# A change to a kernel

A Trainium2 kernel in Tile. Each change is traced through the code before it is run; then its result is given, and at the end why.

## The inputs

From the reference program:

~~~python
D_MODEL = 2048
BATCH = 1
SEQ = 256
DEPTH = 1
MEM_LEN = 256
EPS = 1e-6
SG_CHUNK = 128
SG_GROUPS = 8
SG_WIDTH = D_MODEL // 2
SG_GROUP_DIM = SG_WIDTH // SG_GROUPS
GLA_HEADS = 4
GLA_DK = D_MODEL // 2
GLA_DV = D_MODEL
GLA_HEAD_K = GLA_DK // GLA_HEADS
GLA_HEAD_V = GLA_DV // GLA_HEADS
GLA_GATE_RANK = 16
GLA_TAU = 16.0
GLA_CHUNK = 64
GLA_LOG_DECAY_MIN = -1.0
XA_HEADS = 4
XA_HEAD_DIM = 128
XA_WIDTH = XA_HEADS * XA_HEAD_DIM
D_FF = 5632
CONV_WIDTH = 3
IN_SPLITS = (2 * SG_WIDTH, GLA_DK, GLA_DK, GLA_DV, GLA_DV, GLA_GATE_RANK, D_MODEL, D_MODEL)
N_IN = 2 * SG_WIDTH + 2 * GLA_DK + 2 * GLA_DV + GLA_GATE_RANK + 2 * D_MODEL
kernel_name = 'hybrid_sgmlp_gla_xattn_convffn_block'
_drawn_inputs = setup_inputs
def setup_inputs(seed: int = 0) -> dict:
    key = jax.random.key(seed)
    ks = jax.random.split(key, 32)
    f32 = jnp.float32
    def nrm(k, shape, scale):
        return jax.random.normal(k, shape, f32) * scale
    def gain(k, shape):
        return 1.0 + 0.1 * jax.random.normal(k, shape, f32)
    L, D = DEPTH, D_MODEL
    return {
        'x': nrm(ks[0], (BATCH, SEQ, D), 1.0),
        'mem': nrm(ks[1], (BATCH, MEM_LEN, D), 1.0),
        'pre_norm_mix': gain(ks[2], (L, D)),
        'w_in': nrm(ks[3], (L, D, N_IN), D ** -0.5),
        'sg_ln_g': gain(ks[4], (L, SG_WIDTH)),
        'sg_ln_b': nrm(ks[5], (L, SG_WIDTH), 0.02),
        'sg_w': nrm(ks[6], (L, SG_GROUPS, SG_CHUNK, SG_CHUNK), SG_CHUNK ** -0.5),
        'sg_b': gain(ks[7], (L, SG_GROUPS, SG_CHUNK)),
        'gla_w_gate2': nrm(ks[8], (L, GLA_GATE_RANK, GLA_DK), GLA_GATE_RANK ** -0.5),
        'gla_b_gate': nrm(ks[9], (L, GLA_DK), 0.1),
        'gla_norm_g': gain(ks[10], (L, GLA_HEAD_V)),
        'w_proj_a': nrm(ks[11], (L, SG_WIDTH, D), SG_WIDTH ** -0.5),
        'w_proj_b': nrm(ks[12], (L, GLA_DV, D), GLA_DV ** -0.5),
        'w_out': nrm(ks[13], (L, D, D), D ** -0.5),
        'post_norm_mix': gain(ks[14], (L, D)),
        'pre_norm_xa': gain(ks[15], (L, D)),
        'mem_norm_g': gain(ks[16], (L, D)),
        'xa_wq': nrm(ks[17], (L, D, XA_WIDTH), D ** -0.5),
        'xa_wk': nrm(ks[18], (L, D, XA_WIDTH), D ** -0.5),
        'xa_wv': nrm(ks[19], (L, D, XA_WIDTH), D ** -0.5),
        'xa_wo': nrm(ks[20], (L, XA_WIDTH, D), XA_WIDTH ** -0.5),
        'post_norm_xa': gain(ks[21], (L, D)),
        'pre_norm_ffn': gain(ks[22], (L, D)),
        'ffn_w_up': nrm(ks[23], (L, D, 2 * D_FF), D ** -0.5),
        'ffn_conv_w': nrm(ks[24], (L, CONV_WIDTH, 2 * D_FF), CONV_WIDTH ** -0.5),
        'ffn_conv_b': nrm(ks[25], (L, 2 * D_FF), 0.02),
        'ffn_w_down': nrm(ks[26], (L, D_FF, D), D_FF ** -0.5),
        'post_norm_ffn': gain(ks[27], (L, D)),
    }
def setup_inputs(seed=0):
    import zlib
    import numpy as np
    out = dict(_drawn_inputs(seed))
    spreads = {}
    factors = {'sg_ln_b': 7.495, 'gla_b_gate': 2.765, 'ffn_conv_b': 4.082}
    for name, (base, spread) in spreads.items():
        noise = np.random.default_rng([zlib.crc32(name.encode()), seed]).standard_normal(out[name].shape)
        drawn = base * np.exp(spread * noise) if base else spread * noise
        out[name] = __import__('jax').numpy.asarray(drawn.astype(out[name].dtype))
    for name, factor in factors.items():
        out[name] = (out[name] * factor).astype(out[name].dtype)
    return out
~~~

## The kernel

This version passes the check below. Parts that the changes do not touch are left out, as marked.

~~~python
# ... lines 1 to 5 stand in the diff
from concourse import mybir
from concourse._compat import with_exitstack
F32 = mybir.dt.float32
F32R = mybir.dt.float32r
AF = mybir.ActivationFunctionType
ALU = mybir.AluOpType
AX = mybir.AxisListType
P = 128
S = 256
NT = S // P
D = 2048
KD = D // P
SGW = 1024
SGG = 8
H = 4
DK = 1024
DV = 2048
HV = DV // H
XW = 512
FF = 5632
KF = FF // P
NJ = 2 * KF
EPS = 1e-6
UW = 2048
HW = 1024
C_MIX, C_XA, C_MEM, C_FFN = 0, KD, 2 * KD, 3 * KD
C_CB = 4 * KD
C_CW = C_CB + NJ
C_SGB = C_CW + 3 * NJ
N_COLS = C_SGB + SGG
K_ID, K_M0, K_M1 = 0, P, 3 * P
N_CONST = 5 * P
@with_exitstack
def block_kernel(ctx: ExitStack, tc: tile.TileContext, a, out):
    nc = tc.nc
    def pool(stack, name, bufs=1, space=None, side=None):
        kw = {"space": space} if space is not None else {}
        if side is not None:
            kw["side"] = side
        return stack.enter_context(tc.tile_pool(name=name, bufs=bufs, **kw))
    const = pool(ctx, "const")
    wpool = pool(ctx, "wpool")
    psum = pool(ctx, "psum", 1, bass.MemoryType.PSUM)
    stat = pool(ctx, "stat", 4)
    cols = const.tile([P, N_COLS], F32, name="cols")
    kst = const.tile([P, N_CONST], F32, name="kst")
    neg_half = const.tile([P, 2], F32, name="neg_half")
    ones = const.tile([P, P], F32, name="ones")
    nc.gpsimd.memset(neg_half, -0.5)
    nc.gpsimd.memset(ones, 1.0)
    ident = kst[:, K_ID:K_ID + P]
    def mm_psum(name):
# ... lines 58 to 66 stand in the diff
    def load_raw(src):
        raw = wpool.tile([P, UW], F32, tag="raw", bufs=3, name="raw")
        nc.sync.dma_start(out=raw, in_=src)
        return [raw[:, i * HW:(i + 1) * HW] for i in range(UW // HW)]
    def pieces(w, n, nu):
        for u in range(nu):
            for half in load_raw(w[n, u]):
                yield split_half(half)
    def tok_mm(ps, xT, k, t, wh, wl, first, last):
        xh = xT[:, k, 0, t * P:(t + 1) * P]
        xl = xT[:, k, 1, t * P:(t + 1) * P]
        nc.tensor.matmul(ps, xh, wh, start=first, stop=False)
        nc.tensor.matmul(ps, xl, wh, start=False, stop=False)
        nc.tensor.matmul(ps, xh, wl, start=False, stop=last)
    def tok_block(w, n, xT, K, name, srcs=None):
        ps = [mm_psum(f"{name}_{n}_{t}") for t in range(NT)]
        kp = HW // 512
        for i, (hi, lo) in enumerate(srcs if srcs is not None else pieces(w, n, K * 512 // UW)):
            for kk in range(kp):
                k = i * kp + kk
# ... lines 87 to 92 stand in the diff
        for kk in range(kp):
            k = i * kp + kk
            c = slice(kk * P, (kk + 1) * P)
            big = (ps, hi[:, c], xT[:, k, :, :])
            small = (ps[:, S:2 * S], lo[:, c], xT[:, k, 0, :])
            if k < KD - 1:
                nc.tensor.matmul(*big, start=k == 0, stop=False)
                nc.tensor.matmul(*small, start=False, stop=False)
            else:
                nc.tensor.matmul(*small, start=False, stop=False)
                nc.tensor.matmul(*big, start=False, stop=True)
    def feat_block(w, j, xT, name):
# ... lines 105 to 117 stand in the diff
        nc.vector.tensor_scalar(out=ms, in0=ss, scalar1=scale, scalar2=EPS, op0=ALU.mult, op1=ALU.add)
        r = stat.tile([P, 1], F32, tag="rs", name=f"rs_{name}") if out_ is None else out_
        nc.gpsimd.tensor_tensor(out=r, in0=ms, in1=neg_half[:, 0:1], op=ALU.pow)
        return r
    def row_rstd(xs, p, name, junk_of=None):
        rs = []
        for t in range(NT):
# ... lines 125 to 132 stand in the diff
            rs.append(rstd_of(ss, 1.0 / D, f"{name}_{t}", r))
        return rs
    def row_bcast(rs, dst, name):
        tp = aux_psum(f"rb_{name}")
        for t in range(NT):
            dg = stat.tile([P, P], F32, tag="dg", bufs=2, name=f"dg_{name}_{t}")
            nc.vector.tensor_scalar_mul(dg, ident, rs[t])
            nc.tensor.matmul(tp[:, t * P:(t + 1) * P], ones, dg, start=True, stop=True)
        nc.scalar.copy(out=dst, in_=tp[:, 0:S])
    def split_psum(dst_hi, dst_lo, src, scale=None):
        if scale is None:
            nc.scalar.copy(out=dst_hi, in_=src)
            nc.vector.tensor_tensor(out=dst_lo, in0=src, in1=dst_hi.bitcast(F32), op=ALU.subtract)
        else:
# ... lines 147 to 164 stand in the diff
            nc.tensor.transpose(tp[:, i * P:(i + 1) * P], src[:, i * P:(i + 1) * P], ident)
        tv = tp.rearrange("p (k c) -> p k c", k=4)
        split_psum(dst[:, k0:k0 + 4, 0, t * P:(t + 1) * P], dst[:, k0:k0 + 4, 1, t * P:(t + 1) * P], tv)
    def load_tok(src, p, tag, name, bufs=2):
        ts = []
        for t in range(NT):
            x = p.tile([P, D], F32, tag=tag, bufs=bufs, name=f"{name}_{t}")
            nc.sync.dma_start(out=x, in_=src[t * P:(t + 1) * P, :])
            ts.append(x)
        return ts
    def bcast(p, src, n, tag, name):
# ... lines 176 to 219 stand in the diff
        hT = mp.tile([P, KD, NT, S], F32R, name="hT")
        yaT = mp.tile([P, SGW // P, NT, S], F32R, name="yaT")
        gl = mix.enter_context(ExitStack())
        ep = pool(gl, "gexp", side="right")
        E1 = ep.tile([P, 8, 4, P], F32, name="E1")
        EK = ep.tile([P, 8, 2, P], F32, name="EK")
        rbc = ep.tile([P, S], F32, name="rbc")
# ... lines 227 to 323 stand in the diff
                    nc.scalar.activation(out=la, in_=la, func=AF.Ln, bias=1.0)
                for i, (la, mn) in enumerate(zip(las, mns)):
                    nc.vector.tensor_tensor(out=la, in0=mn, in1=la, op=ALU.subtract)
                    nc.vector.tensor_scalar(out=la, in0=la, scalar1=1.0 / 16.0, scalar2=-1.0,
# ... lines 328 to 369 stand in the diff
                for fi in range(2):
                    f = 2 * h + fi
                    for which, w, T in (("k", a["w_k"], KT), ("q", a["w_q"], QT)):
                        sc = 1.0 if which == "k" else 1.0 / 16.0
                        ps = feat_block(w, f, hT, which)
                        tq = qp.tile([P, S], F32, tag="tq", bufs=2, name="tq")
# ... lines 376 to 378 left out
                        e = EK[:, f, :, :] if which == "k" else E1[:, f, 0:4:2, :]
                        nc.vector.tensor_tensor(
                            out=T[:, fi, 0:S].rearrange("p (a c) -> p a c", a=2),
                            in0=tq.rearrange("p (a c) -> p a c", a=2), in1=e, op=ALU.mult)
                        if which == "k":
# ... lines 384 to 402 stand in the diff
        with ExitStack() as st:
            gp = pool(st, "gla", side="right")
            for h in range(H):
                vps = tok_block(a["w_v"], h, hT, KD, "v")
# ... lines 407 to 412 left out
                for t in range(NT):
# ... lines 414 to 420 left out
                    for i, (l, r) in enumerate(mms):
                        nc.tensor.matmul(ops, l, r, start=i == 0, stop=i == len(mms) - 1)
                    yb = gp.tile([P, HV], F32, tag="yb", bufs=3, name=f"yb_{h}_{t}")
                    ss = stat.tile([P, 1], F32, tag="ss", name=f"sso_{h}_{t}")
# ... lines 425 to 431 stand in the diff
            sp = pool(st, "mg", side="right")
            for n in range(4):
                acc = [None] * NT
                for wm, wp, yT, K in ((a["w_ma"], a["w_pa"], yaT, SGW // P), (a["w_mb"], a["w_pb"], ybT, KD)):
                    ps = tok_block(wm, n, hT, KD, "m")
                    sgs = []
                    for t in range(NT):
                        sg = sp.tile([P, 512], F32, tag="sgm", bufs=3, name=f"sgm_{n}_{t}")
                        nc.scalar.activation(out=sg, in_=ps[t], func=AF.Sigmoid, scale=rs[t])
                        sgs.append(sg)
                    ps = tok_block(wp, n, yT, K, "p")
                    for t in range(NT):
                        pr = sp.tile([P, 512], F32, tag="pr", bufs=5, name=f"pr_{n}_{t}")
                        nc.vector.tensor_tensor(out=pr, in0=ps[t], in1=sgs[t], op=ALU.mult)
                        if acc[t] is None:
# ... lines 447 to 486 stand in the diff
            nc.vector.tensor_scalar_mul(rsc, rx[t], 128 ** -0.5)
            for h2 in range(2):
                sps = aux_psum(f"sc_{t}_{h2}")
                for i in range(2):
# ... lines 491 to 499 left out
                for i in range(2):
                    nc.scalar.activation(out=pn[:, i, :], in_=sv[:, i, :], func=AF.Exp, scale=rsc,
                                         bias=mx[:, i:i + 1], accum_out=sm[:, i:i + 1])
                ri = stat.tile([P, 2], F32, tag="ri", name="ri")
                nc.vector.reciprocal(out=ri, in_=sm)
# ... lines 505 to 514 stand in the diff
                for t in range(NT):
                    nc.tensor.transpose(tp[:, (m * NT + t) * P:(m * NT + t + 1) * P],
                                        pns[t * 2 + h // 2][:, h % 2, m * P:(m + 1) * P], ident)
            pT = xp.tile([P, NT, S], F32, tag="pT", bufs=2, name=f"pT_{h}")
            nc.vector.tensor_copy(out=pT, in_=tp.rearrange("p (m s) -> p m s", m=2))
            ops = aux_psum(f"xo_{h}")
            for m in range(NT):
# ... lines 522 to 537 stand in the diff
                nc.gpsimd.memset(hd[:, 0:2], 0.0)
                nc.scalar.copy(out=hd[:, 2:], in_=ps[:, S:2 * S])
                nc.vector.tensor_tensor(out=hd[:, 2:], in0=ps[:, 0:S], in1=hd[:, 2:], op=ALU.add)
                nc.vector.tensor_tensor(out=hd[:, 2:], in0=hd[:, 2:], in1=rb3, op=ALU.mult)
                w0 = C_CW + 3 * j
                nc.scalar.activation(out=cv, in_=hd[:, 2:], func=AF.Identity,
                                     scale=cols[:, w0 + 2:w0 + 3], bias=cols[:, C_CB + j:C_CB + j + 1])
                nc.vector.scalar_tensor_tensor(out=cv, in0=hd[:, 1:S + 1], scalar=cols[:, w0 + 1:w0 + 2],
                                               in1=cv, op0=ALU.mult, op1=ALU.add)
                nc.vector.scalar_tensor_tensor(out=cv, in0=hd[:, 0:S], scalar=cols[:, w0:w0 + 1],
                                               in1=cv, op0=ALU.mult, op1=ALU.add)
                return cv
            def glu(i, cs):
# ... lines 551 to 568 stand in the diff
    return np.ascontiguousarray(
        w.reshape(K // (ku * P), ku, P, N // 512, 512).transpose(3, 0, 2, 1, 4)
    ).reshape(N // 512, K // (ku * P), P, UW)
def _feat_layout(w):
    K, N = w.shape
# ... lines 574 to 582 left out
    after = (s > t).astype(np.float32)
# ... lines 584 to 591 left out
    part = {n: w_in[:, o[i]:o[i + 1]] for i, n in enumerate(("sg", "q", "k", "v", "og", "glr", "ma", "mb"))}
    gate2 = np.zeros((33, DK), np.float32)
    gate2[:16] = w["gla_w_gate2"][0]
    gate2[32] = w["gla_b_gate"][0]
    glr = np.zeros((D, P), np.float32)
# ... lines 597 to 599 left out
    cols = np.concatenate(
        [col(w[n][0]) for n in ("pre_norm_mix", "pre_norm_xa", "mem_norm_g", "pre_norm_ffn")]
        + [col(w["ffn_conv_b"][0])]
        + [w["ffn_conv_w"][0].reshape(3, NJ, P).transpose(2, 1, 0).reshape(P, 3 * NJ)]
        + [w["sg_b"][0].T],
        axis=1,
# ... lines 606 to 639 left out
    aps = {
        n: nc.dram_tensor(f"in_{n}", v.shape, mybir.dt.from_np(v.dtype), kind="ExternalInput").ap()
        for n, v in arrays.items()
    }
# ... lines 644 to 648 left out
~~~

## The check

Each version is built for the chip and then run in the instruction-level simulator with its race detector on. The run must end, and the outputs must be finite and agree with the reference within bounds. A version can fail by a data race, a semaphore race, a deadlock, NaN or inf, wrong values, a read of memory that it has not written, or a refusal by the build. The simulator fills memory that was never written with NaN and refuses most reads of bytes that still belong to an earlier tile. Tile gives a tile its slot at its first write; tiles of one tag take their slots in the order in which the code first writes them, while other ready work may be reordered; a deadlock over slots is found when the kernel is built. The race detector takes semaphore waits and drains, with what follows from them, as order. Queue order serves between TensorE's matmuls and transposes, except in the row-tile case below; on another engine it does not order a compute instruction's write after an earlier compute instruction's read, whatever the distance. It also counts as data races, when nothing orders them, two engines on one PSUM bank and 32-partition quadrant, reads included; two matmuls from different row tiles of one tiling mode into one bank and quadrant; and two Pool instructions in which different Q7 cores both read or both write the same 16 partitions, the cores being counted from each operand's start partition. A wait on an engine's compute instruction covers its earlier compute instructions. Most reads of SBUF or PSUM bytes last written under another tensor's name are refused, padding included.

## Change 1, to the kernel above

~~~diff
--- before.py
+++ after.py
@@ -1,5 +1,6 @@
 import math
 from contextlib import ExitStack
+from functools import partial
 import numpy as np
 import concourse.bass as bass
 import concourse.tile as tile
@@ -58,9 +59,17 @@
         return psum.tile([P, 512], F32, tag="mm", bufs=6, name=name)
     def aux_psum(name):
         return psum.tile([P, 512], F32, tag="aux", bufs=2, name=name)
-    def split_half(raw):
-        hi = wpool.tile([P, HW], F32R, tag="hi", bufs=4, name="hi")
-        lo = wpool.tile([P, HW], F32R, tag="lo", bufs=4, name="lo")
+    later = []
+    def step():
+        if later:
+            later.pop(0)()
+    def flush():
+        while later:
+            step()
+    def split_half(raw, p=None, bufs=4):
+        p = wpool if p is None else p
+        hi = p.tile([P, HW], F32R, tag="hi", bufs=bufs, name="hi")
+        lo = p.tile([P, HW], F32R, tag="lo", bufs=bufs, name="lo")
         nc.scalar.copy(out=hi, in_=raw)
         nc.vector.tensor_tensor(out=lo, in0=raw, in1=hi.bitcast(F32), op=ALU.subtract)
         return hi, lo
@@ -87,6 +96,8 @@
                 c = slice(kk * 512, (kk + 1) * 512)
                 for t in range(NT):
                     tok_mm(ps[t], xT, k, t, hi[:, c], lo[:, c], k == 0, k == K - 1)
+            if i > 0:
+                step()
         return ps
     def feat_piece(ps, xT, i, hi, lo):
         kp = HW // P
@@ -105,13 +116,18 @@
         ps = mm_psum(f"{name}_{j}")
         for i, (hi, lo) in enumerate(pieces(w, j, KD * P // UW)):
             feat_piece(ps, xT, i, hi, lo)
+            step()
         return ps
-    def feat_pair(w, js, xT, name):
+    def feat_pair(w, js, xT, name, gains):
         pss = [mm_psum(f"{name}_{j}") for j in js]
         raws = [load_raw(w[j, 0]) for j in js]
+        for _ in range(4):
+            next(gains)
         for i in range(UW // HW):
             for ps, raw in zip(pss, raws):
                 feat_piece(ps, xT, i, *split_half(raw[i]))
+                next(gains, None)
+                next(gains, None)
         return pss
     def rstd_of(ss, scale, name, out_=None):
         ms = stat.tile([P, 1], F32, tag="ms", name=f"ms_{name}")
@@ -125,8 +141,8 @@
             ss4 = stat.tile([P, 4], F32, tag="ss4", name=f"ss4_{name}_{t}")
             for n in range(4):
                 junk = junk_of(t, n) if junk_of else p.tile([P, 512], F32, tag="junk", bufs=2, name=f"jk_{name}")
-                nc.scalar.activation(out=junk, in_=xs[t][:, n * 512:(n + 1) * 512], func=AF.Square,
-                                     accum_out=ss4[:, n:n + 1])
+                src = xs(t, n) if callable(xs) else xs[t][:, n * 512:(n + 1) * 512]
+                nc.scalar.activation(out=junk, in_=src, func=AF.Square, accum_out=ss4[:, n:n + 1])
             ss = stat.tile([P, 1], F32, tag="ss", name=f"ss_{name}_{t}")
             nc.vector.reduce_sum(out=ss, in_=ss4, axis=AX.X)
             r = const.tile([P, 1], F32, name=f"r_{name}_{t}")
@@ -147,18 +163,18 @@
             nc.scalar.activation(out=dst_hi, in_=src, func=AF.Copy, scale=scale)
             nc.vector.scalar_tensor_tensor(
                 out=dst_lo, in0=src, scalar=scale, in1=dst_hi.bitcast(F32), op0=ALU.mult, op1=ALU.subtract)
-    def gain_T(xs, c0, dst, name):
+    def gain_steps(xs, c0, dst, name):
         for k2 in range(KD // 2):
             tp = mm_psum(f"ntp_{name}_{k2}")
             for kk in range(2):
                 for t in range(NT):
                     k = 2 * k2 + kk
-                    nc.tensor.transpose(tp[:, (kk * NT + t) * P:(kk * NT + t + 1) * P],
-                                        xs[t][:, k * P:(k + 1) * P], ident)
+                    nc.tensor.transpose(tp[:, (kk * NT + t) * P:(kk * NT + t + 1) * P], xs(t, k), ident)
             for kk in range(2):
                 k = 2 * k2 + kk
                 split_psum(dst[:, k, 0, :], dst[:, k, 1, :], tp[:, kk * S:(kk + 1) * S],
                            scale=cols[:, c0 + k:c0 + k + 1])
+            yield
     def transp_split(src, t, dst, k0, name):
         tp = aux_psum(name)
         for i in range(4):
@@ -176,44 +192,69 @@
         b = p.tile([P, n], F32, tag=tag, name=name)
         nc.sync.dma_start(out=b, in_=src.partition_broadcast(P))
         return b
-    def post_norm(w, xT, K, xs, gbc, ygs, p, name, groups, done=None):
+    def post_norm(w, xT, K, xs, gbc, ygs, p, name, tail, wp=None, done=None, hook=None):
+        nu = K * 512 // UW
+        kp = HW // 512
         ss4 = [stat.tile([P, 4], F32, tag="ss4", name=f"ss4_{name}_{t}") for t in range(NT)]
+        part = {}
         def leave(ps, n, t):
             sl = slice(n * 512, (n + 1) * 512)
-            junk = p.tile([P, 512], F32, tag="junk", bufs=2, name=f"jk_{name}")
-            nc.scalar.activation(out=junk, in_=ps, func=AF.Square, accum_out=ss4[t][:, n:n + 1])
-            nc.vector.tensor_tensor(out=ygs[t][:, sl], in0=ps, in1=gbc[:, sl], op=ALU.mult)
+            def square():
+                junk = p.tile([P, 512], F32, tag="junk", bufs=2, name=f"jk_{name}")
+                nc.scalar.activation(out=junk, in_=ps, func=AF.Square, accum_out=ss4[t][:, n:n + 1])
+            def gain():
+                nc.vector.tensor_tensor(out=ygs[t][:, sl], in0=ps, in1=gbc[:, sl], op=ALU.mult)
+            for f in (square, gain) if t == 0 or n in tail else (gain, square):
+                f()
+            if n == 2:
+                part[t] = stat.tile([P, 1], F32, tag="ss", name=f"ssy_{name}_{t}")
+                nc.vector.reduce_sum(out=part[t], in_=ss4[t][:, 0:3], axis=AX.X)
+                nc.vector.tensor_scalar(out=part[t], in0=part[t], scalar1=1.0 / D, scalar2=EPS, op0=ALU.mult, op1=ALU.add)
         def finish(t):
-            ss = stat.tile([P, 1], F32, tag="ss", name=f"ssy_{name}_{t}")
-            nc.vector.reduce_sum(out=ss, in_=ss4[t], axis=AX.X)
-            r = rstd_of(ss, 1.0 / D, f"y{name}_{t}")
+            ms = stat.tile([P, 1], F32, tag="ms", name=f"msy_{name}_{t}")
+            nc.vector.tensor_scalar(out=ms, in0=ss4[t][:, 3:4], scalar1=1.0 / D, scalar2=part[t],
+                                    op0=ALU.mult, op1=ALU.add)
+            r = stat.tile([P, 1], F32, tag="rs", name=f"rsy_{name}_{t}")
+            nc.gpsimd.tensor_tensor(out=r, in0=ms, in1=neg_half[:, 0:1], op=ALU.pow)
             for n in range(4):
                 sl = slice(n * 512, (n + 1) * 512)
                 nc.vector.scalar_tensor_tensor(
                     out=ygs[t][:, sl], in0=ygs[t][:, sl], scalar=r, in1=xs[t][:, sl], op0=ALU.mult, op1=ALU.add)
                 if done is not None:
                     done(t, sl)
-        for ns in groups:
-            last = 3 in ns
-            if len(ns) == 1:
-                ps = tok_block(w, ns[0], xT, K, name)
-                for t in range(NT):
-                    leave(ps[t], ns[0], t)
-                if last:
-                    for t in range(NT):
-                        finish(t)
-            else:
-                held = [list(pieces(w, n, K * 512 // UW)) for n in ns]
-                for t in range(NT):
-                    for n, hl in zip(ns, held):
-                        ps = mm_psum(f"{name}_{n}_{t}")
-                        for k in range(K):
-                            hi, lo = hl[k // 2]
-                            c = slice(k % 2 * 512, (k % 2 + 1) * 512)
-                            tok_mm(ps, xT, k, t, hi[:, c], lo[:, c], k == 0, k == K - 1)
-                        leave(ps, n, t)
-                    if last:
-                        finish(t)
+        head = [n for n in range(4) if n not in tail]
+        for n in head:
+            ps = tok_block(w, n, xT, K, name)
+            for t in range(NT):
+                leave(ps[t], n, t)
+            if hook is not None and n == 0:
+                hook()
+        if not tail:
+            for t in range(NT):
+                finish(t)
+            return
+        pss = {(n, t): mm_psum(f"{name}_{n}_{t}") for n in tail for t in range(NT)}
+        held = []
+        for n, keep in tail.items():
+            for i, half in enumerate(h for u in range(nu) for h in load_raw(w[n, u])):
+                keeping = i >= nu * (UW // HW) - keep
+                hi, lo = split_half(half, wp if keeping else None)
+                ks = range(i * kp, (i + 1) * kp)
+                if keeping:
+                    held.append((n, ks, hi, lo))
+                else:
+                    for kk, k in enumerate(ks):
+                        c = slice(kk * 512, (kk + 1) * 512)
+                        for t in range(NT):
+                            tok_mm(pss[n, t], xT, k, t, hi[:, c], lo[:, c], k == 0, k == K - 1)
+        for t in range(NT):
+            for n, ks, hi, lo in held:
+                for kk, k in enumerate(ks):
+                    c = slice(kk * 512, (kk + 1) * 512)
+                    tok_mm(pss[n, t], xT, k, t, hi[:, c], lo[:, c], k == 0, k == K - 1)
+                if k == K - 1:
+                    leave(pss[n, t], n, t)
+            finish(t)
     mt = ctx.enter_context(ExitStack())
     with ExitStack() as mix:
         mp = pool(mix, "mp", side="left")
@@ -227,97 +268,97 @@
         glr = ep.tile([33, S], F32, name="glr")
         gate2 = ep.tile([33, DK], F32, name="gate2")
         kr = ep.tile([P, 4, P], F32R, name="kr")
-        with ExitStack() as st:
-            sp = pool(st, "sg", side="right")
-            bst = [sp.tile([P, 2, 6], F32, tag="bst", bufs=2, name=f"bst_{t}") for t in range(NT)]
-            vv = [sp.tile([P, SGW], F32, tag="vv", bufs=2, name=f"vv_{t}") for t in range(NT)]
-            uu = [sp.tile([P, SGW], F32, tag="uu", bufs=2, name=f"uu_{t}") for t in range(NT)]
-            sgw = sp.tile([P, SGG, P], F32, name="sgw")
-            with ExitStack() as st2:
-                xp0 = pool(st2, "sp0", side="right")
-                xh = [[xp0.tile([P, HW], F32, name=f"x0_{t}_{i}") for i in range(2)] for t in range(NT)]
-                def load_x(i):
-                    for t in range(NT):
-                        nc.sync.dma_start(out=xh[t][i], in_=a["x"][t * P:(t + 1) * P, i * HW:(i + 1) * HW])
-                nc.sync.dma_start(out=kst, in_=a["kst"])
-                nc.sync.dma_start(out=cols, in_=a["cols"])
-                first = [wpool.tile([P, UW], F32, tag="raw", bufs=3, name="raw") for _ in range(2)]
-                def load_first(u, i):
-                    c = slice(i * HW, (i + 1) * HW)
-                    nc.sync.dma_start(out=first[u][:, c], in_=a["w_sg"][2, u, :, c])
-                load_first(0, 0)
-                load_x(0)
-                load_first(0, 1)
-                load_x(1)
-                load_first(1, 0)
-                load_first(1, 1)
-                def first_pieces():
-                    for r in first:
-                        for i in range(2):
-                            yield split_half(r[:, i * HW:(i + 1) * HW])
-                    for u in (2, 3):
-                        for half in load_raw(a["w_sg"][2, u]):
-                            yield split_half(half)
-                class XV:
-                    def __init__(self, t):
-                        self.t = t
-                    def __getitem__(self, ix):
-                        c = ix[1]
-                        i = c.start // HW
-                        return xh[self.t][i][ix[0], c.start - i * HW:c.stop - i * HW]
-                xv = [XV(t) for t in range(NT)]
-                gain_T(xv, C_MIX, hT, "mix")
-                ps = tok_block(a["w_sg"], 2, hT, KD, "sg", first_pieces())
-                rs = row_rstd(xv, xp0, "mix")
-                row_bcast(rs, rbc, "mix")
-            nc.sync.dma_start(out=gate2, in_=a["gate2"])
-            nc.sync.dma_start(out=sgw, in_=a["sg_wT"])
-            nc.gpsimd.affine_select(
-                out=sgw, in_=sgw, pattern=[[0, SGG], [1, P]], compare_op=ALU.is_ge,
-                fill=0.0, base=0, channel_multiplier=-1)
-            lng = bcast(sp, a["sg_ln_g"], SGW, "lng", "lng")
-            lnb = bcast(sp, a["sg_ln_b"], SGW, "lnb", "lnb")
-            def sg_v(ps, n):
-                for t in range(NT):
-                    sl = slice((n - 2) * 512, (n - 1) * 512)
-                    nc.scalar.activation(out=vv[t][:, sl], in_=ps[t], func=AF.Gelu, scale=rs[t])
-                    nc.vector.bn_stats(out=bst[t][:, n - 2, :], in_=vv[t][:, sl])
-            def sg_u(ps, n):
-                for t in range(NT):
-                    nc.scalar.activation(out=uu[t][:, n * 512:(n + 1) * 512], in_=ps[t], func=AF.Gelu, scale=rs[t])
-            sg_v(ps, 2)
-            sg_v(tok_block(a["w_sg"], 3, hT, KD, "sg"), 3)
+        sp = pool(gl, "sg", side="right")
+        bst = [sp.tile([P, 2, 6], F32, tag="bst", bufs=2, name=f"bst_{t}") for t in range(NT)]
+        vv = [sp.tile([P, SGW], F32, tag="vv", bufs=2, name=f"vv_{t}") for t in range(NT)]
+        uu = [sp.tile([P, SGW], F32, tag="uu", bufs=2, name=f"uu_{t}") for t in range(NT)]
+        sgw = sp.tile([P, SGG, P], F32, name="sgw")
+        with ExitStack() as st2:
+            xp0 = pool(st2, "sp0", side="right")
+            xh = [[xp0.tile([P, 512], F32, name=f"x0_{t}_{i}") for i in range(4)] for t in range(NT)]
+            first = [wpool.tile([P, UW], F32, tag="raw", bufs=3, name="raw") for _ in range(2)]
+            def load_x(i):
+                for t in range(NT):
+                    nc.sync.dma_start(out=xh[t][i], in_=a["x"][t * P:(t + 1) * P, i * 512:(i + 1) * 512])
+            def load_first(u, i):
+                c = slice(i * HW, (i + 1) * HW)
+                nc.sync.dma_start(out=first[u][:, c], in_=a["w_sg"][2, u, :, c])
+            nc.sync.dma_start(out=ident, in_=a["kst"][:, K_ID:K_ID + P])
+            load_first(0, 0)
+            load_x(0)
+            nc.sync.dma_start(out=cols, in_=a["cols"])
+            load_first(0, 1)
+            load_x(1)
+            load_first(1, 0)
+            load_x(2)
+            load_first(1, 1)
+            load_x(3)
+            warm = aux_psum("warm")
+            for _ in range(12):
+                nc.tensor.matmul(warm[:, 0:P], ones, ones, start=True, stop=True)
+            def halves():
+                for r in first:
+                    for i in range(2):
+                        yield r[:, i * HW:(i + 1) * HW]
+                for u in (2, 3):
+                    yield from load_raw(a["w_sg"][2, u])
+            gains = gain_steps(lambda t, k: xh[t][k // 4][:, k % 4 * P:(k % 4 + 1) * P], C_MIX, hT, "mix")
+            def first_pieces():
+                next(gains)
+                for half in halves():
+                    next(gains, None)
+                    yield split_half(half)
+            ps = tok_block(a["w_sg"], 2, hT, KD, "sg", first_pieces())
+            rs = row_rstd(lambda t, n: xh[t][n], xp0, "mix")
+            row_bcast(rs, rbc, "mix")
+        nc.sync.dma_start(out=kst[:, P:], in_=a["kst"][:, P:])
+        nc.sync.dma_start(out=gate2, in_=a["gate2"])
+        nc.sync.dma_start(out=sgw, in_=a["sg_wT"])
+        nc.gpsimd.affine_select(
+            out=sgw, in_=sgw, pattern=[[0, SGG], [1, P]], compare_op=ALU.is_ge,
+            fill=0.0, base=0, channel_multiplier=-1)
+        lng = bcast(sp, a["sg_ln_g"], SGW, "lng", "lng")
+        lnb = bcast(sp, a["sg_ln_b"], SGW, "lnb", "lnb")
+        def sg_v(ps, n):
             for t in range(NT):
-                mv = stat.tile([P, 2], F32, tag="mv", name=f"mv_{t}")
-                nc.vector.bn_aggr(out=mv, in_=bst[t])
-                r = rstd_of(mv[:, 1:2], 1.0, f"ln_{t}")
-                nc.vector.tensor_scalar(out=vv[t], in0=vv[t], scalar1=mv[:, 0:1], scalar2=r,
-                                        op0=ALU.subtract, op1=ALU.mult)
-                nc.vector.tensor_tensor(out=vv[t], in0=vv[t], in1=lng, op=ALU.mult)
-                nc.vector.tensor_tensor(out=vv[t], in0=vv[t], in1=lnb, op=ALU.add)
-            ps = feat_block(a["w_glr"], 0, hT, "glr")
-            nc.scalar.copy(out=glr[0:32, :], in_=ps[0:32, S:2 * S])
-            nc.vector.tensor_tensor(out=glr[0:32, :], in0=ps[0:32, 0:S], in1=glr[0:32, :], op=ALU.add)
-            nc.vector.tensor_tensor(out=glr[0:32, :], in0=glr[0:32, :], in1=rbc[0:32, :], op=ALU.mult)
-            nc.vector.memset(glr[32:33, :], 1.0)
-            sg_u(tok_block(a["w_sg"], 0, hT, KD, "sg"), 0)
-            with ExitStack() as st2:
-                lp = pool(st2, "lp", side="right")
-                nc.scalar.copy(out=kr, in_=kst[:, K_M0:K_M0 + 4 * P].rearrange("p (a c) -> p a c", a=4))
-                lh = lp.tile([P, NT * 2, 512], F32R, name="lh")
-                ll = lp.tile([P, NT * 2, 512], F32R, name="ll")
-                las, mns = [], []
-                for t in range(NT):
-                    for n in range(2):
-                        gps = aux_psum(f"gate_{t}_{n}")
-                        nc.tensor.matmul(gps, glr[:, t * P:(t + 1) * P], gate2[:, n * 512:(n + 1) * 512],
-                                         start=True, stop=True)
-                        la = lp.tile([P, 512], F32, tag="la", bufs=4, name="la")
-                        mn = lp.tile([P, 512], F32, tag="mn", bufs=4, name="mn")
-                        nc.scalar.activation(out=la, in_=gps, func=AF.Abs)
-                        nc.vector.tensor_scalar_min(mn, gps, 0.0)
-                        las.append(la)
-                        mns.append(mn)
+                sl = slice((n - 2) * 512, (n - 1) * 512)
+                nc.scalar.activation(out=vv[t][:, sl], in_=ps[t], func=AF.Gelu, scale=rs[t])
+                nc.vector.bn_stats(out=bst[t][:, n - 2, :], in_=vv[t][:, sl])
+        def sg_u(ps, n):
+            for t in range(NT):
+                nc.scalar.activation(out=uu[t][:, n * 512:(n + 1) * 512], in_=ps[t], func=AF.Gelu, scale=rs[t])
+        sg_v(ps, 2)
+        sg_v(tok_block(a["w_sg"], 3, hT, KD, "sg"), 3)
+        for t in range(NT):
+            mv = stat.tile([P, 2], F32, tag="mv", name=f"mv_{t}")
+            nc.vector.bn_aggr(out=mv, in_=bst[t])
+            r = rstd_of(mv[:, 1:2], 1.0, f"ln_{t}")
+            nc.vector.tensor_scalar(out=vv[t], in0=vv[t], scalar1=mv[:, 0:1], scalar2=r,
+                                    op0=ALU.subtract, op1=ALU.mult)
+            nc.vector.tensor_tensor(out=vv[t], in0=vv[t], in1=lng, op=ALU.mult)
+            nc.vector.tensor_tensor(out=vv[t], in0=vv[t], in1=lnb, op=ALU.add)
+        ps = feat_block(a["w_glr"], 0, hT, "glr")
+        nc.scalar.copy(out=glr[0:32, :], in_=ps[0:32, S:2 * S])
+        nc.vector.tensor_tensor(out=glr[0:32, :], in0=ps[0:32, 0:S], in1=glr[0:32, :], op=ALU.add)
+        nc.vector.tensor_tensor(out=glr[0:32, :], in0=glr[0:32, :], in1=rbc[0:32, :], op=ALU.mult)
+        nc.vector.memset(glr[32:33, :], 1.0)
+        with ExitStack() as st2:
+            lp = pool(st2, "lp", side="right")
+            nc.scalar.copy(out=kr, in_=kst[:, K_M0:K_M0 + 4 * P].rearrange("p (a c) -> p a c", a=4))
+            lh = lp.tile([P, NT * 2, 512], F32R, name="lh")
+            ll = lp.tile([P, NT * 2, 512], F32R, name="ll")
+            las, mns = [], []
+            def gate(t, n):
+                gps = aux_psum(f"gate_{t}_{n}")
+                nc.tensor.matmul(gps, glr[:, t * P:(t + 1) * P], gate2[:, n * 512:(n + 1) * 512],
+                                 start=True, stop=True)
+                la = lp.tile([P, 512], F32, tag="la", bufs=4, name="la")
+                mn = lp.tile([P, 512], F32, tag="mn", bufs=4, name="mn")
+                nc.scalar.activation(out=la, in_=gps, func=AF.Abs)
+                nc.vector.tensor_scalar_min(mn, gps, 0.0)
+                las.append(la)
+                mns.append(mn)
+            def decay():
                 for la in las:
                     nc.scalar.activation(out=la, in_=la, func=AF.Exp, scale=-1.0)
                 for la in las:
@@ -328,42 +369,61 @@
                                             op0=ALU.mult, op1=ALU.max)
                     nc.scalar.copy(out=lh[:, i, :], in_=la)
                     nc.vector.tensor_tensor(out=ll[:, i, :], in0=la, in1=lh[:, i, :].bitcast(F32), op=ALU.subtract)
-                for f in range(8):
-                    cps = aux_psum(f"cum_{f}")
-                    for t in range(NT):
-                        i, c = t * 2 + f // 4, slice((f % 4) * P, (f % 4 + 1) * P)
-                        for part in (lh, ll):
-                            nc.tensor.matmul(cps[:, t * S:(t + 1) * S], part[:, i, c], kr[:, 2 * t:2 * t + 2, :],
-                                             start=part is lh, stop=part is ll)
-                    nc.scalar.activation(out=E1[:, f, :, :], in_=cps.rearrange("p (a c) -> p a c", a=4), func=AF.Exp)
-                    nc.scalar.activation(out=EK[:, f, :, :],
-                                         in_=cps.rearrange("p (a b c) -> p a b c", a=2, b=2)[:, :, 0, :],
-                                         func=AF.Exp, scale=-1.0)
-                    for t in range(NT):
-                        rb = rbc[:, t * P:(t + 1) * P]
-                        for e in (E1[:, f, 2 * t, :], E1[:, f, 2 * t + 1, :], EK[:, f, t, :]):
-                            nc.vector.tensor_tensor(out=e, in0=e, in1=rb, op=ALU.mult)
+            def cum(f):
+                cps = aux_psum(f"cum_{f}")
+                for t in range(NT):
+                    i, c = t * 2 + f // 4, slice((f % 4) * P, (f % 4 + 1) * P)
+                    for part in (lh, ll):
+                        nc.tensor.matmul(cps[:, t * S:(t + 1) * S], part[:, i, c], kr[:, 2 * t:2 * t + 2, :],
+                                         start=part is lh, stop=part is ll)
+                nc.scalar.activation(out=E1[:, f, :, :], in_=cps.rearrange("p (a c) -> p a c", a=4), func=AF.Exp)
+                nc.scalar.activation(out=EK[:, f, :, :],
+                                     in_=cps.rearrange("p (a b c) -> p a b c", a=2, b=2)[:, :, 0, :],
+                                     func=AF.Exp, scale=-1.0)
+                for t in range(NT):
+                    rb = rbc[:, t * P:(t + 1) * P]
+                    for e in (E1[:, f, 2 * t, :], E1[:, f, 2 * t + 1, :], EK[:, f, t, :]):
+                        nc.vector.tensor_tensor(out=e, in0=e, in1=rb, op=ALU.mult)
+            def gating(n, t):
+                sps = aux_psum(f"sps_{n}_{t}")
+                for i in range(4):
+                    g = n * 4 + i
+                    nc.tensor.matmul(sps[:, i * P:(i + 1) * P], sgw[:, g, :], vv[t][:, g * P:(g + 1) * P],
+                                     start=True, stop=True)
+                ya = sp.tile([P, 512], F32, tag="ya", bufs=2, name=f"ya_{n}_{t}")
+                for i in range(4):
+                    g = n * 4 + i
+                    nc.vector.scalar_tensor_tensor(
+                        out=ya[:, i * P:(i + 1) * P], in0=sps[:, i * P:(i + 1) * P],
+                        scalar=cols[:, C_SGB + g:C_SGB + g + 1], in1=uu[t][:, g * P:(g + 1) * P],
+                        op0=ALU.add, op1=ALU.mult)
+                later.append(lambda: transp_split(ya, t, yaT, 4 * n, f"yat_{n}_{t}"))
+            later += [partial(gate, t, n) for t in range(NT) for n in range(2)] + [decay]
+            sg_u(tok_block(a["w_sg"], 0, hT, KD, "sg"), 0)
+            flush()
+            later += [partial(cum, f) for f in range(8)]
             sg_u(tok_block(a["w_sg"], 1, hT, KD, "sg"), 1)
-            for n in (0, 1):
-                for t in range(NT):
-                    sps = aux_psum(f"sps_{n}_{t}")
-                    for i in range(4):
-                        g = n * 4 + i
-                        nc.tensor.matmul(sps[:, i * P:(i + 1) * P], sgw[:, g, :], vv[t][:, g * P:(g + 1) * P],
-                                         start=True, stop=True)
-                    ya = sp.tile([P, 512], F32, tag="ya", bufs=2, name=f"ya_{n}_{t}")
-                    for i in range(4):
-                        g = n * 4 + i
-                        nc.vector.scalar_tensor_tensor(
-                            out=ya[:, i * P:(i + 1) * P], in0=sps[:, i * P:(i + 1) * P],
-                            scalar=cols[:, C_SGB + g:C_SGB + g + 1], in1=uu[t][:, g * P:(g + 1) * P],
-                            op0=ALU.add, op1=ALU.mult)
-                    transp_split(ya, t, yaT, 4 * n, f"yat_{n}_{t}")
+            flush()
+        later += [partial(gating, n, t) for n in range(2) for t in range(NT)]
         ap_ = pool(mix, "atp", side="left")
         gnbc = bcast(ap_, a["gla_norm_g"], HV, "gnbc", "gnbc")
         ATs = []
         with ExitStack() as st:
             qp = pool(st, "qkp", side="right")
+            def attend(h, KT, QT):
+                aps = aux_psum(f"att_{h}")
+                for i, c in enumerate((0, P, S)):
+                    for kk in range(2):
+                        nc.tensor.matmul(aps[:, i * P:(i + 1) * P], KT[:, kk, c:c + P], QT[:, kk, c:c + P],
+                                         start=kk == 0, stop=kk == 1)
+                AT = qp.tile([P, 3, P], F32, tag="AT", bufs=2, name=f"AT_{h}")
+                nc.scalar.copy(out=AT, in_=aps[:, 0:3 * P].rearrange("p (a c) -> p a c", a=3))
+                nc.gpsimd.affine_select(
+                    out=AT[:, 0:2, :], in_=AT[:, 0:2, :], pattern=[[0, 2], [1, P]], compare_op=ALU.is_ge,
+                    fill=0.0, base=0, channel_multiplier=-1)
+                AS = ap_.tile([P, 2, 3, P], F32R, name=f"AS_{h}")
+                split_psum(AS[:, 0, :, :], AS[:, 1, :, :], AT)
+                ATs.append(AS)
             for h in range(H):
                 QT = qp.tile([P, 2, S + P], F32, tag="QT", bufs=2, name=f"QT_{h}")
                 KT = qp.tile([P, 2, S + P], F32, tag="KT", bufs=2, name=f"KT_{h}")
@@ -384,19 +444,8 @@
                             nc.vector.tensor_tensor(out=T[:, fi, S:S + P], in0=tq[:, 0:P], in1=E1[:, f, 1, :], op=ALU.mult)
                         else:
                             nc.vector.tensor_tensor(out=T[:, fi, S:S + P], in0=tq[:, P:S], in1=E1[:, f, 3, :], op=ALU.mult)
-                aps = aux_psum(f"att_{h}")
-                for i, c in enumerate((0, P, S)):
-                    for kk in range(2):
-                        nc.tensor.matmul(aps[:, i * P:(i + 1) * P], KT[:, kk, c:c + P], QT[:, kk, c:c + P],
-                                         start=kk == 0, stop=kk == 1)
-                AT = qp.tile([P, 3, P], F32, tag="AT", bufs=2, name=f"AT_{h}")
-                nc.scalar.copy(out=AT, in_=aps[:, 0:3 * P].rearrange("p (a c) -> p a c", a=3))
-                nc.gpsimd.affine_select(
-                    out=AT[:, 0:2, :], in_=AT[:, 0:2, :], pattern=[[0, 2], [1, P]], compare_op=ALU.is_ge,
-                    fill=0.0, base=0, channel_multiplier=-1)
-                AS = ap_.tile([P, 2, 3, P], F32R, name=f"AS_{h}")
-                split_psum(AS[:, 0, :, :], AS[:, 1, :, :], AT)
-                ATs.append(AS)
+                later.insert(0, partial(attend, h, KT, QT))
+            flush()
         gl.close()
         bp = pool(mix, "ybp", side="left")
         ybT = bp.tile([P, KD, NT, S], F32R, name="ybT")
@@ -425,7 +474,8 @@
                     nc.scalar.activation(out=yb, in_=ops, func=AF.Square, accum_out=ss)
                     r = rstd_of(ss, 1.0 / HV, f"o_{h}_{t}")
                     nc.vector.scalar_tensor_tensor(out=yb, in0=ops, scalar=r, in1=g, op0=ALU.mult, op1=ALU.mult)
-                    transp_split(yb, t, ybT, 4 * h, f"ybt_{h}_{t}")
+                    later.append(partial(transp_split, yb, t, ybT, 4 * h, f"ybt_{h}_{t}"))
+            flush()
         mpool = pool(mt, "mtp", side="right")
         mT = mpool.tile([P, KD, NT, S], F32R, name="mT")
         with ExitStack() as st:
@@ -447,40 +497,54 @@
                             acc[t] = pr
                         else:
                             nc.vector.tensor_tensor(out=pr, in0=pr, in1=acc[t], op=ALU.add)
-                            transp_split(pr, t, mT, 4 * n, f"mt_{n}_{t}")
-    res = pool(ctx, "res", side="left")
-    x3 = [res.tile([P, D], F32, name=f"x3_{t}") for t in range(NT)]
+                            later.append(partial(transp_split, pr, t, mT, 4 * n, f"mt_{n}_{t}"))
+            flush()
+    x3p = pool(ctx, "x3p", side="left")
+    x3 = [x3p.tile([P, D], F32, name=f"x3_{t}") for t in range(NT)]
+    rb3 = x3p.tile([P, S], F32, name="rb3")
+    fs = ctx.enter_context(ExitStack())
+    ftp = pool(fs, "ftp", side="left")
+    fT = ftp.tile([P, KD, NT, S], F32R, name="fT")
+    def chunk(xs):
+        return lambda t, k: xs[t][:, k * P:(k + 1) * P]
     with ExitStack() as xa:
         yp = pool(xa, "yp1", side="left")
         x2 = [yp.tile([P, D], F32, name=f"x2_{t}") for t in range(NT)]
-        memT = yp.tile([P, KD, NT, S], F32R, name="memT")
         with ExitStack() as st:
             sp = pool(st, "sp1", side="right")
+            ms = load_tok(a["mem"], sp, "xin", "mem")
             gbc = bcast(yp, a["post_norm_mix"], D, "gbc", "gbc_mix")
-            ms = load_tok(a["mem"], sp, "xin", "mem")
-            rm = row_rstd(ms, yp, "mem")
-            for t in range(NT):
-                nc.vector.tensor_scalar_mul(ms[t], ms[t], rm[t])
-            gain_T(ms, C_MEM, memT, "mem")
             xs = load_tok(a["x"], sp, "xr", "xr")
-            post_norm(a["w_o"], mT, KD, xs, gbc, x2, yp, "mix", [(0,), (1,), (2,), (3,)])
+            mg = gain_steps(chunk(ms), C_MEM, fT, "mem")
+            def norm_mem():
+                rm = row_rstd(ms, yp, "mem")
+                for t in range(NT):
+                    nc.vector.tensor_scalar_mul(ms[t], ms[t], rm[t])
+                later.extend([partial(next, mg, None)] * 8)
+            post_norm(a["w_o"], mT, KD, xs, gbc, x2, yp, "mix", {}, hook=norm_mem)
+            flush()
         mt.close()
         xp = pool(xa, "xa", side="right")
-        hT = xp.tile([P, KD, NT, S], F32R, name="h2T")
         kT = xp.tile([P, H, S], F32, name="kT")
         qT = xp.tile([P, H, S], F32, name="qT")
         vt = xp.tile([P, NT, XW], F32, name="vt")
+        oT = xp.tile([P, H, NT, S], F32R, name="oT")
+        hs = xa.enter_context(ExitStack())
+        hp = pool(hs, "h2p", side="right")
+        hT = hp.tile([P, KD, NT, S], F32R, name="h2T")
         def head_feat(w, j, xT, dst, name):
             ps = feat_block(w, j, xT, name)
             tq = xp.tile([P, S], F32, tag="tq", bufs=2, name="tqx")
             nc.scalar.copy(out=tq, in_=ps[:, S:2 * S])
             nc.vector.tensor_tensor(out=dst[:, j, :], in0=ps[:, 0:S], in1=tq, op=ALU.add)
+        later += [lambda: None] * 2 + [partial(next, gain_steps(chunk(x2), C_XA, hT, "xa"), None)] * 8
         for j in range(H):
-            head_feat(a["xa_wk"], j, memT, kT, "xk")
-        gain_T(x2, C_XA, hT, "xa")
+            head_feat(a["xa_wk"], j, fT, kT, "xk")
+        flush()
         rx = row_rstd(x2, yp, "xa")
         for j in range(H):
             head_feat(a["xa_wq"], j, hT, qT, "xq")
+        hs.close()
         pns = []
         for t in range(NT):
             rsc = stat.tile([P, 1], F32, tag="rsc", name="rsc")
@@ -505,10 +569,9 @@
                 for i in range(2):
                     nc.vector.tensor_scalar_mul(pn[:, i, :], pn[:, i, :], ri[:, i:i + 1])
                 pns.append(pn)
-        vps = tok_block(a["xa_wv"], 0, memT, KD, "xv")
+        vps = tok_block(a["xa_wv"], 0, fT, KD, "xv")
         for t in range(NT):
             nc.scalar.copy(out=vt[:, t, :], in_=vps[t])
-        oT = xp.tile([P, H, NT, S], F32R, name="oT")
         for h in range(H):
             tp = aux_psum(f"ptp_{h}")
             for m in range(NT):
@@ -522,16 +585,13 @@
                 nc.tensor.matmul(ops[:, 0:S], vt[:, m, h * P:(h + 1) * P], pT[:, m, :], start=m == 0, stop=m == NT - 1)
             split_psum(oT[:, h, 0, :], oT[:, h, 1, :], ops[:, 0:S])
         gbc = bcast(yp, a["post_norm_xa"], D, "gbc", "gbc_xa")
-        post_norm(a["xa_wo"], oT, H, x2, gbc, x3, yp, "xa", [(0,), (1,), (2, 3)])
+        wo = pool(xa, "woh", side="right")
+        post_norm(a["xa_wo"], oT, H, x2, gbc, x3, yp, "xa", {2: 2, 3: 2}, wo)
     with ExitStack() as ff:
         fp = pool(ff, "ff", side="right")
         act = fp.tile([P, KF, NT, S], F32R, name="act")
         with ExitStack() as up:
-            hp = pool(up, "hp", side="left")
-            hT = hp.tile([P, KD, NT, S], F32R, name="h3T")
-            rb3 = hp.tile([P, S], F32, name="rb3")
-            gain_T(x3, C_FFN, hT, "ffn")
-            tp_ = pool(up, "tp_", side="right")
+            tp_ = pool(up, "tp_", side="left")
             def conv(ps, j):
                 hd = tp_.tile([P, S + 2], F32, tag="hd", bufs=3, name="hd")
                 cv = tp_.tile([P, S], F32, tag="cv", bufs=4, name="cv")
@@ -551,18 +611,19 @@
                 nc.scalar.activation(out=cs[0], in_=cs[0], func=AF.Gelu_apprx_tanh)
                 nc.vector.tensor_tensor(out=cs[0], in0=cs[0], in1=cs[1], op=ALU.mult)
                 split_psum(act[:, i, 0, :], act[:, i, 1, :], cs[0])
-            pss = feat_pair(a["w_up"], (0, KF), hT, "up")
+            pss = feat_pair(a["w_up"], (0, KF), fT, "up", gain_steps(chunk(x3), C_FFN, fT, "ffn"))
             row_bcast(row_rstd(x3, tp_, "ffn", lambda t, n: act[:, 4 + 4 * t + n, :, :].rearrange("p a c -> p (a c)")), rb3, "ffn")
             glu(0, [conv(pss[0], 0), conv(pss[1], KF)])
             for i in range(1, KF):
-                glu(i, [conv(feat_block(a["w_up"], j, hT, "up"), j) for j in (i, KF + i)])
+                glu(i, [conv(feat_block(a["w_up"], j, fT, "up"), j) for j in (i, KF + i)])
+        fs.close()
         with ExitStack() as dn:
             yp = pool(dn, "yp2", side="left")
             gbc = bcast(yp, a["post_norm_ffn"], D, "gbc", "gbc_ffn")
             y = [yp.tile([P, D], F32, name=f"y_{t}") for t in range(NT)]
             def store(t, sl):
                 nc.sync.dma_start(out=out[t * P:(t + 1) * P, sl], in_=y[t][:, sl])
-            post_norm(a["w_dn"], act, KF, x3, gbc, y, yp, "ffn", [(0,), (1,), (2,), (3,)], store)
+            post_norm(a["w_dn"], act, KF, x3, gbc, y, yp, "ffn", {3: 4}, done=store)
 def _tok_layout(w):
     K, N = w.shape
     ku = UW // 512
~~~

### Trace

1. Hunks in the diff's order.
- Import of `partial`.
- `later`, `step`, `flush`: a FIFO of deferred emitters. `split_half` gains a pool argument.
- `tok_block` and `feat_block` call `step()` between pieces. `feat_pair` draws from `gains`.
- `row_rstd` accepts a callable. `gain_T` becomes the generator `gain_steps` (mm PSUM tag).
- `post_norm`: split partial sums (`part`, tag "ss"), a `tail` dict, `wp`, `hook`.
- Start-up: pool "sg" moves into `gl`; x arrives in 512-wide tiles; `kst` loads in two parts; warm-up matmuls go on an aux tile.
- `gate`, `decay`, `cum`, `gating` become functions queued in `later`; the transposes of `ya` (tag "ya", bufs 2) are queued separately.
- `attend` is deferred by inserting it at the front of `later`.
- The transposes of `yb` and `pr` are deferred.
- `x3p`, `ftp`, `fT` are new; memT and the FFN hT share `fT`.
- Cross attention: `oT` moves, `hp` is closed early, pool "woh" is added.
- FFN: `tp_` moves left, `fs.close()` is added, tail is `{3: 4}`.

2. Start-up writers. `ident` comes from `nc.sync.dma_start(out=ident, in_=a["kst"][:, K_ID:K_ID + P])`, ahead of the first transpose. `cols` follows and is read by the split after it. The rest of `kst` comes from `kst[:, P:]`, before `kr` reads `K_M0`, which equals P. `warm` reads only `ones`, filled by the memset. Every byte has a writer under its own name. `first_pieces` draws one gain step and then one more per half, so at piece 0 two steps have written chunks 0 to 3 while the piece uses k = 0, 1. At piece 7, `next(gains, None)` is already exhausted and all 16 chunks are written. The generators line up.

3. Does "sg", kept open longer, overflow SBUF? Fixed part: wpool is 24576 + 16384 + 16384 = 57344 bytes. Const and stat printed so far come to about 7200. With `lp` open: mp 48 KiB, gexp 32, sg 32, lp 32, making 144 KiB = 147456, total about 212000 against about 212,800. That is the same nesting as in the old code, where `lp` sat inside `sg`. After `lp` closes, the new overlap is qp (QT 6 KiB, KT 6, AT 3, tq 2 = 17) plus atp (gnbc 2, AS 12 = 14), which is 31 KiB in place of lp's 32. It fits on the printed lines. Right-side pools still nest: gexp, sg, then qp, with qp closed before `gl.close()`.

4. The gate and decay queue. The five items run within the seven steps of `tok_block` for sg 0. `la` and `mn` have bufs 4 for four gates, and `decay` comes after all four. Each `gps` is released by Abs and the min, neither of which waits on later code. Then eight `cum` items get seven steps plus `flush()`. Each `cps` is read by two Exp activations whose outputs are fixed tiles. No circular need appears here.

5. The gating queue: `later += [partial(gating, n, t) for n in range(2) for t in range(NT)]` gives g00, g01, g10, g11. Each call ends with `later.append(lambda: transp_split(ya, t, yaT, 4 * n, ...))`, so a transpose joins the end of the FIFO. For h = 0, each of four `feat_block` calls has nu = 16*128/2048 = 1, thus two halves and two steps, eight steps in all. `attend` is inserted only after the head's loop. By hand:
- step 1 runs g00, queue g01 g10 g11 T00;
- step 2 runs g01, queue g10 g11 T00 T01;
- step 3 runs g10;
- step 4 runs g11, queue T00 T01 T10 T11;
- steps 5 to 8 run T00, T01, T10, T11.

In the old code each transpose followed its gating at once.

6. Is `ya` with bufs=2 enough for that order? ya_00 and ya_01 take both slots. The first write of ya_10 (the `scalar_tensor_tensor` of step 3) needs ya_00's slot. That slot is free only when T00's transposes have read ya_00, and T00 is written in step 5. The scheduler may run T00 ahead of the blocked write, since other ready work may be reordered, so this alone is not yet a cycle. The question becomes whether T00 can be ready.

7. T00 begins with `tp = aux_psum(name)`, and `gating` begins with `sps = aux_psum(...)`. Both use tag "aux", bufs=2. First writes within the tag keep code order: sps_00, sps_01, sps_10, sps_11, tp(T00). Following the slots:
- sps_00 and sps_01 are read into ya_00 and ya_01 and then released.
- The matmuls of sps_10 and sps_11 read `sgw` and `vv`, both complete, and take both aux slots.
- sps_10 is released only after the four vector ops that write ya_10. sps_11 likewise needs ya_11.
- ya_10 needs ya_00's slot, so it needs T00; ya_11 needs ya_01's slot, so it needs T01.
- T00's first transpose needs a third aux slot, so it needs sps_10 or sps_11 released.

The cycle is closed: ya_10 write, T00, aux slot, sps_10 release, ya_10 write.

8. Is there an escape? Moving tp ahead of sps_10 would break the tag's code order. Other aux users cannot help: `cum` tiles are flushed earlier and the first `attend` comes after T11 or later. The six "mm" buffers are another tag. Engine reordering does not free a slot. The cycle therefore holds on every schedule, and a slot deadlock is found when the kernel is built.

9. Remaining places. `yb` has bufs 3 with two transposes pending per head, drained by the seven steps of the next v block; no aux-reading producer precedes them there. In `post_norm` for xa, K = 4, nu = 1, two halves per n; keep 2 for n = 2 and 3 makes four held pairs in "woh" with bufs 4, enough. Four `pss` tiles fit in six mm buffers. For ffn, nu = 11, 22 halves, keep 4 fills wpool's four hi slots exactly. `part` at n = 2 holds ss/D + EPS and `finish` adds the fourth column over D, which is algebraically the old value; its pointer `scalar2` and `in0` both start at partition 0 of SBUF, as the Trainium skill's VectorE page asks of two inputs.

10. FFN space: x3p 17 KiB, fT 32, act 88, tp_ 7 match the old res, hp, act, tp_ total, so no refusal over space shows. The shared `fT` is rewritten in FFN after the xv matmuls read it, which Tile tracks by tile access.

11. Weighing: the slot cycle between "ya" (2) and "aux" (2) is certain and met at build, before any simulated data could be wrong. No earlier refusal shows in the printed lines. The forecast is a deadlock.

Verdict before the run: it deadlocks (chance of passing: 4 in 100).

### Result

The version deadlocked.

~~~text
DeadlockException: Deadlock detected!
Tile ya_1_0_1146 (needed by I-1147, InstTensorScalarPtr from kernel.py::396) is waiting for a slot of tag 'ya' of pool 'sg' (bufs=2); all of that tag's slots are held by ya_0_0_1078, ya_0_1_1108.
Tile yat_0_0_1209 (needed by I-1210, InstMatmult from kernel.py::181) is waiting for a slot of tag 'aux' of pool 'psum' (bufs=2); all of that tag's slots are held by sps_1_0_1141, sps_1_1_1171.
Tile KT_2_1518 (needed by I-1578, InstTensorTensor from kernel.py::440) is waiting for a slot of tag 'KT' of pool 'qkp' (bufs=2); all of that tag's slots are held by KT_0_1049, KT_1_1311.
Tile QT_2_1517 (needed by I-1626, InstTensorTensor from kernel.py::440) is waiting for a slot of tag 'QT' of pool 'qkp' (bufs=2); all of that tag's slots are held by QT_0_1048, QT_1_1310.
Tile tq_1671 (needed by I-1672, InstActivation from kernel.py::436) is waiting for a slot of tag 'tq' (without tag= or offset=, a tile's tag is its name) of pool 'qkp' (bufs=2); all of that tag's slots are held by tq_1575, tq_1623.
Tile v_0_0_1954 (needed by I-1962, InstMatmult from kernel.py::87) is waiting for a slot of tag 'mm' of pool 'psum' (bufs=6); all of that tag's slots are held by k_5_1628, k_6_1726, k_7_1835, q_5_1676, q_6_1787, q_7_1883.
Tile hi_2026 (needed by I-2028, InstTensorCopy from kernel.py::73) is waiting for a slot of tag 'hi' (without tag= or offset=, a tile's tag is its name) of pool 'wpool' (bufs=4); all of that tag's slots are held by hi_1958, hi_1974, hi_1992, hi_2008.
Tile raw_2134 (needed by I-2135, InstDMACopy from kernel.py::78) is waiting for a slot of tag 'raw' (without tag= or offset=, a tile's tag is its name) of pool 'wpool' (bufs=3); all of that tag's slots are held by raw_2024, raw_2058, raw_2100.
If the tiles on a line above must be live at the same time, raise bufs= for their tag or give some of them another tag.
  line 706, in kernel: with tile.TileContext(nc) as tc:
~~~

## Trying a fix

Steps 5 to 8 found it: `ya_1_0_1146` waits on `ya_0_0_1078`, while `yat_0_0_1209` waits on `sps_1_0_1141` and `sps_1_1_1171`. The other lines follow. Each transpose can be put ahead of the gating reusing its slot; more `ya` buffers would cost 4 KiB beside `lp`.

~~~diff
--- before.py
+++ after.py
@@ -398,5 +398,5 @@
                         scalar=cols[:, C_SGB + g:C_SGB + g + 1], in1=uu[t][:, g * P:(g + 1) * P],
                         op0=ALU.add, op1=ALU.mult)
-                later.append(lambda: transp_split(ya, t, yaT, 4 * n, f"yat_{n}_{t}"))
+                later.insert(1, lambda: transp_split(ya, t, yaT, 4 * n, f"yat_{n}_{t}"))
             later += [partial(gate, t, n) for t in range(NT) for n in range(2)] + [decay]
             sg_u(tok_block(a["w_sg"], 0, hT, KD, "sg"), 0)
~~~

The order becomes g00, g01, T00, T01, g10, g11, T10, T11, still eight steps. The first two transposes get aux slots once `sps_0_0` and `sps_0_1` are read, and free both `ya` slots before they are wanted again. No byte is added. The risk lies in whatever the deadlock hid, such as a race around `fT`. The printed lines show none. Chance of passing: 85 in 100.

The patched version passed the check.

The run confirms the new order and that no second fault lay behind the deadlock; it was not run on a chip. The patch cures the fault. Each transpose still trails its gating by two steps, where the change let it trail by four. "More `ya` buffers would cost 4 KiB" is too high: a third buffer, 2 KiB, would break the cycle, though step 3's total of about 212000 of about 212,800 bytes leaves less than that beside `lp`. No other printed place needs mending.

## Why change 1 failed

The deciding rule comes from the check's text: tiles of one tag are first written in code order, and the build reports a slot deadlock. A deferred consumer must therefore not stand behind producers that wait for a slot only it can free while they hold every slot that it needs itself.

Before the change, `transp_split(ya, t, yaT, 4 * n, f"yat_{n}_{t}")` stood directly after its gating, so a ya slot was freed before the third gating.

On a chip. The build stops while the instructions are being ordered, so no program exists and nothing reaches a chip.

The trace in hindsight. Steps 5 to 7 decided it: the hand-run queue, the two ya slots, then the third aux tile. The trace named no second fault, and none showed. Step 3's space total and step 9's remark on `yb` rest partly on left-out lines. The patched version's pass settles that the space, the deferred `yb` and `pr` transposes, and the shared `fT` meet the check.

To carry over. When a consumer is deferred through a queue, write out the queue's real order and, for each tag, count tiles held before the deferred consumer's own tile comes up; check whether those holders wait on that same consumer through another tag.
